# Modulated decoder layer: gated attention heads, causal convolution branch, gated feed-forward

A Trainium2 kernel in Tile, and a series of changes to it. Each change is traced through the code, then its result is given.

The kernel keeps most activations transposed, as [128 features, 512 tokens] tiles, in 67 slots of one tag `t`. Each projection weight block is loaded by SP, all but `wg` into a `raw` tile, and split by ScalarE and GpSimd into a high and a low float32r part; `mm3` then sums three matmuls per block into a PSUM bank. `ada_pair` computes the modulation columns, either on VectorE or on GpSimd and ScalarE. PSUM banks are shared out under three tags, `mm`, `at` and `cv`, and ScalarE and VectorE empty them. SP keeps its written order, the other engines may be reordered, and recorded reads and writes of each tile supply every wait that the data needs and every slot release.

## The inputs

The reference program's inputs, by name, type and shape:

~~~text
x: float32 [1, 512, 1024]
c: float32 [1, 1024]
ada_w: float32 [1, 1024, 6144]
ada_b: float32 [1, 6144]
mix_pre_g: float32 [1, 1024]
mix_post_g: float32 [1, 1024]
w_in: float32 [1, 1024, 6152]
qk_conv_w: float32 [1, 4, 2048]
qk_conv_b: float32 [1, 2048]
igate_b: float32 [1, 4]
fgate_b: float32 [1, 4]
ml_norm_g: float32 [1, 1024]
cv_dw_w: float32 [1, 31, 1024]
cv_dw_b: float32 [1, 1024]
cv_ln_g: float32 [1, 1024]
cv_ln_b: float32 [1, 1024]
w_out: float32 [1, 2048, 1024]
ffn_pre_g: float32 [1, 1024]
ffn_post_g: float32 [1, 1024]
ffn_up: float32 [1, 1024, 5632]
ffn_conv_w: float32 [1, 3, 5632]
ffn_conv_b: float32 [1, 5632]
ffn_down: float32 [1, 2816, 1024]
~~~

## The kernel

This version passes the check below.

~~~python
from contextlib import ExitStack
import numpy as np
import concourse.bass as bass
import concourse.tile as tile
from concourse import mybir
from concourse._compat import with_exitstack
from concourse.masks import make_identity
F32 = mybir.dt.float32
F32R = mybir.dt.float32r
BF16 = mybir.dt.bfloat16
AF = mybir.ActivationFunctionType
ALU = mybir.AluOpType
PSUM = bass.MemoryType.PSUM
P = 128
D = 1024
T = 512
KT = D // P
NT = T // P
H = 4
DH = 256
DFF = 2816
NF = DFF // P
CK = 31
EPS = 1e-6
SLOTS = 67
ADAS = 6
WSLOTS = 20
RAWS = 2
VEC = {}
_n = 0
for _name, _w in [
    ("ada_b", 48), ("mix_pre_g", 8), ("mix_post_g", 8), ("ffn_pre_g", 8), ("ffn_post_g", 8),
    ("ml_norm_g", 8), ("cv_dw_b", 8), ("cv_ln_g", 8), ("cv_ln_b", 8), ("qk_conv_b", 16),
    ("ffn_conv_b", 44), ("qk_conv_w", 64), ("cv_dw_w", 248), ("ffn_conv_w", 132), ("gate_b", 32),
]:
    VEC[_name] = (_n, _n + _w)
    _n += _w
NVEC = _n
@with_exitstack
def decoder_layer(ctx, tc, xT, c, adaT, vecs, w_glu, w_qko, w_v, w_g, w_out, w_up, w_down, out):
    nc = tc.nc
    V, S, G, PE = nc.vector, nc.scalar, nc.gpsimd, nc.tensor
    const = ctx.enter_context(tc.tile_pool(name="const", bufs=1))
    slots = ctx.enter_context(tc.tile_pool(name="slots", bufs=SLOTS))
    wpool = ctx.enter_context(tc.tile_pool(name="wpool", bufs=WSLOTS))
    raws = ctx.enter_context(tc.tile_pool(name="raws", bufs=RAWS))
    adas = ctx.enter_context(tc.tile_pool(name="adas", bufs=ADAS))
    small = ctx.enter_context(tc.tile_pool(name="small", bufs=6))
    psum = ctx.enter_context(tc.tile_pool(name="psum", bufs=1, space=PSUM))
    def slot(name, dt=F32):
        return slots.tile([P, T], dt, tag="t", name=name)
    def mmbank(name):
        return psum.tile([P, T], F32, tag="mm", bufs=4, name=name)
    def atbank(name):
        return psum.tile([P, T], F32, tag="at", bufs=2, name=name)
    def cvbank(name):
        return psum.tile([P, T], F32, tag="cv", bufs=2, name=name)
    ident = const.tile([P, P], F32, name="ident")
    make_identity(nc, ident)
    ones = const.tile([P, P], F32, name="ones")
    V.memset(ones, 1.0)
    tri = const.tile([P, P], F32, name="tri")
    G.affine_select(out=tri, in_=ones, pattern=[[1, P]], compare_op=ALU.is_ge, fill=0.0, base=0, channel_multiplier=-1)
    cmask = const.tile([P, P], F32, name="cmask")
    V.memset(cmask, 0.0)
    G.affine_select(out=cmask, in_=cmask, pattern=[[1, P]], compare_op=ALU.is_ge, fill=1e30, base=0, channel_multiplier=-1)
    zero = const.tile([P, 1], F32, name="zero")
    V.memset(zero, 0.0)
    mhalf = const.tile([P, NT], F32, name="mhalf")
    V.memset(mhalf, -0.5)
    ones_r = const.tile([P, 2], F32R, name="ones_r")
    V.tensor_copy(ones_r, ones[:, :2])
    vec = const.tile([P, NVEC], F32, name="vec")
    cb = const.tile([P, D], F32, name="cb")
    xt = [slot(f"x{j}") for j in range(KT)]
    for j in range(KT):
        nc.sync.dma_start(xt[j], xT[:, j, :])
    nc.sync.dma_start(cb, c.partition_broadcast(P))
    nc.sync.dma_start(vec, vecs)
    wg = const.tile([P, KT * 2 * H], F32, name="wg")
    nc.sync.dma_start(wg, w_g)
    def vcol(name, i):
        a = VEC[name][0] + i
        return vec[:, a : a + 1]
    def vcols(name, i, n):
        a = VEC[name][0] + i
        return vec[:, a : a + n]
    S.activation(cb, cb, AF.Silu)
    mod = const.tile([P, 48], F32, name="mod")
    def ada_pair(idx, engines):
        part = small.tile([P, 4], F32, tag="adap", name=f"adap{idx}")
        for i in range(4):
            r = adas.tile([P, T], F32, tag="ada", name=f"ada{idx}_{i}")
            nc.sync.dma_start(r, adaT[idx][:, i * T : (i + 1) * T])
            cc = cb[:, (i % 2) * T : (i % 2 + 1) * T]
            if engines[i // 2] == "v":
                junk = small.tile([P, T], BF16, tag="junk", bufs=1, name=f"junk{idx}_{i}")
                V.scalar_tensor_tensor(out=junk, in0=r, scalar=1.0, in1=cc, op0=ALU.mult, op1=ALU.mult, accum_out=part[:, i : i + 1])
            else:
                G.tensor_tensor(out=r, in0=r, in1=cc, op=ALU.mult)
                S.activation(r, r, AF.Copy, accum_out=part[:, i : i + 1])
        for i in range(2):
            k = 2 * idx + i
            V.scalar_tensor_tensor(out=mod[:, k : k + 1], in0=part[:, 2 * i : 2 * i + 1], scalar=part[:, 2 * i + 1 : 2 * i + 2],
                                   in1=vcol("ada_b", k), op0=ALU.add, op1=ALU.add)
    gs2 = const.tile([P, KT], F32, name="gs2")
    gp1 = const.tile([P, KT], F32, name="gp1")
    gp2 = const.tile([P, KT], F32, name="gp2")
    def w_split(src, name, pool=None, tag="w"):
        n = src.shape[1]
        pool = pool or wpool
        hi = pool.tile([P, T], F32R, tag=tag, name=f"{name}h")
        lo = pool.tile([P, T], F32R, tag=tag, name=f"{name}l")
        S.activation(hi[:, :n], src, AF.Copy)
        G.tensor_tensor(out=lo[:, :n], in0=src, in1=hi[:, :n].bitcast(F32), op=ALU.subtract)
        return hi, lo
    def w_load(view, name, pool=None, tag="w"):
        n = view.shape[1]
        r = raws.tile([P, 2048], F32, tag="raw", name=name)
        nc.sync.dma_start(r[:, :n], view)
        return [w_split(r[:, a : min(a + T, n)], f"{name}_{a}", pool, tag) for a in range(0, n, T)]
    def blk(pieces, b):
        hi, lo = pieces[b // 4]
        a = (b % 4) * P
        return hi[:, a : a + P], lo[:, a : a + P]
    def mm3(ps, a, b, start, stop):
        PE.matmul(ps, a[0], b[0], start=start, stop=False)
        PE.matmul(ps, a[0], b[1], start=False, stop=False)
        PE.matmul(ps, a[1], b[0], start=False, stop=stop)
    def colsum(acc, n, name):
        ps = atbank(name)
        for i in range(n // P):
            PE.matmul(ps[:, i : i + 1], acc[:, i * P : (i + 1) * P], ones[:, :1], start=True, stop=True)
        return ps
    def bcast(col, n, name):
        ps = atbank(name)
        for i in range(n // P):
            PE.matmul(ps[:, i * P : (i + 1) * P], col[:, i : i + 1].to_broadcast([P, P]), ident, start=True, stop=True)
        return ps
    def rms_bcast(ps, n, scale, name):
        m = n // P
        t = small.tile([P, NT], F32, tag="rt", name=f"{name}_t")
        V.tensor_scalar(out=t[:, :m], in0=ps[:, :m], scalar1=scale, scalar2=EPS, op0=ALU.mult, op1=ALU.add)
        r = small.tile([P, NT], F32, tag="rr", name=f"{name}_r")
        G.tensor_tensor(out=r[:, :m], in0=t[:, :m], in1=mhalf[:, :m], op=ALU.pow)
        return bcast(r, n, f"{name}_b")
    def rms_factor(acc, n, scale, name):
        return rms_bcast(colsum(acc, n, f"{name}_s"), n, scale, name)
    xs = atbank("rx_s")
    for j in range(KT):
        sq = slot(f"xsq{j}")
        S.activation(sq, xt[j], AF.Square)
        for tt in range(NT):
            PE.matmul(xs[:, tt : tt + 1], sq[:, tt * P : (tt + 1) * P], ones[:, :1], start=j == 0 and tt == 0, stop=j == KT - 1,
                      skip_group_check=True)
    rps = rms_bcast(xs, T, 1.0 / D, "rx")
    rb = slot("rb")
    S.activation(rb, rps, AF.Copy)
    u = [None] * KT
    def make_u(j, src, n, gs, sh, rb, hi, lo, name):
        t = slots.tile([P, T], F32, tag="t", name=f"{name}t")[:, :n]
        V.scalar_tensor_tensor(out=t, in0=src, scalar=gs, in1=rb, op0=ALU.mult, op1=ALU.mult)
        S.activation(hi, t, AF.Identity, bias=sh)
        V.scalar_tensor_tensor(out=lo, in0=t, scalar=sh, in1=hi.bitcast(F32), op0=ALU.add, op1=ALU.subtract)
    glu_ps = {}
    G0 = 8
    glu_w = {}
    def glu_weights(i):
        glu_w[i] = w_load(w_glu[i], f"wglu{i}", *((slots, "t") if i < G0 // 2 else ()))
    for j in range(KT):
        ada_pair(j, "vv")
        t1 = small.tile([P, 1], F32, tag="t1", name=f"t1_{j}")
        V.tensor_scalar(out=t1, in0=mod[:, 2 * j : 2 * j + 1], scalar1=1.0, scalar2=vcol("mix_pre_g", j), op0=ALU.add, op1=ALU.mult)
        hi, lo = slot(f"uh{j}", F32R), slot(f"ul{j}", F32R)
        make_u(j, xt[j], T, t1, mod[:, 2 * j + 1 : 2 * j + 2], rb, hi, lo, f"u{j}")
        u[j] = (hi, lo)
        if j in (0, 1, 2, 4):
            glu_weights(len(glu_w))
    tiles0 = []
    for i in range(G0):
        bank = mmbank(f"glu{i}") if i < 4 else cvbank(f"glu{i}") if i < 6 else atbank(f"glu{i}")
        tiles0.append((bank, i // 2, i % 2))
    for k in range(KT):
        for ps, pr, half in tiles0:
            mm3(ps, blk(glu_w[pr], half * KT + k), u[k], k == 0, k == KT - 1)
    for ps, pr, half in tiles0:
        glu_ps[pr, half] = ps
    cvx = [None] * KT
    def glu_gate(i):
        t = slot(f"gt{i}")
        S.activation(t, glu_ps[i, 1], AF.Tanh, scale=0.5)
        V.scalar_tensor_tensor(out=t, in0=t, scalar=1.0, in1=glu_ps[i, 0], op0=ALU.add, op1=ALU.mult)
        cvx[i] = t
    def proj(ps, pieces, off):
        for k in range(KT):
            mm3(ps, blk(pieces, off + k), u[k], k == 0, k == KT - 1)
    for i in range(G0 // 2):
        glu_gate(i)
    wgh, wgl = w_split(wg, "wg")
    gps = atbank("gates")
    for k in range(KT):
        gs = slice(k * 2 * H, (k + 1) * 2 * H)
        mm3(gps[: 2 * H, :], (wgh[:, gs], wgl[:, gs]), u[k], k == 0, k == KT - 1)
    grow = slot("grow")[: 2 * H, :]
    S.activation(grow, gps[: 2 * H, :], AF.Copy)
    gtp = atbank("gatesT")
    gv = gtp[:, : NT * 2 * H].rearrange("p (t g) -> p t g", t=NT)
    for tt in range(NT):
        PE.transpose(gv[:, tt, :], grow[:, tt * P : (tt + 1) * P], ident[: 2 * H, : 2 * H])
    gz = const.tile([P, NT, 2 * H], F32, name="gz")
    V.tensor_tensor(out=gz, in0=gv, in1=vcols("gate_b", 0, NT * 2 * H).rearrange("p (t g) -> p t g", t=NT), op=ALU.add)
    def g16(name):
        return const.tile([P, NT, H], F32, name=name)
    fpre = gz[:, :, H : 2 * H]
    fa, fe, fu, fl, fr, lf = (g16(f"g_{i}") for i in ("fa", "fe", "fu", "fl", "fr", "lf"))
    S.activation(fa, fpre, AF.Abs)
    S.activation(fe, fa, AF.Exp, scale=-1.0)
    V.tensor_scalar(out=fu, in0=fe, scalar1=1.0, scalar2=None, op0=ALU.add)
    S.activation(fl, fu, AF.Ln)
    V.reciprocal(fr, fu)
    V.scalar_tensor_tensor(out=fa, in0=fu, scalar=-1.0, in1=fe, op0=ALU.add, op1=ALU.subtract)
    V.tensor_tensor(out=fr, in0=fr, in1=fa, op=ALU.mult)
    V.tensor_tensor(out=fl, in0=fl, in1=fr, op=ALU.subtract)
    V.scalar_tensor_tensor(out=lf, in0=fpre, scalar=0.0, in1=fl, op0=ALU.min, op1=ALU.subtract)
    fps = atbank("fcum")
    fv = fps[:, : NT * H].rearrange("p (t h) -> p t h", t=NT)
    for tt in range(NT):
        for cc in range(tt + 1):
            PE.matmul(fv[:, tt, :], tri if cc == tt else ones, lf[:, cc, :], start=cc == 0, stop=cc == tt)
    Fc, ga = g16("Fc"), g16("ga")
    V.tensor_copy(Fc, fv)
    V.tensor_tensor(out=ga, in0=gz[:, :, :H], in1=Fc, op=ALU.subtract)
    aps = atbank("aT")
    for tt in range(NT):
        PE.matmul(aps[:H, tt * P : (tt + 1) * P], ga[:, tt, :], ident, start=True, stop=True)
    Mr = const.tile([H, T], F32, name="Mr")
    V.tensor_tensor_scan(out=Mr, data0=aps[:H, :], data1=zero[:H, :].to_broadcast([H, T]), initial=0.0, op0=ALU.max, op1=ALU.max)
    mps = atbank("mtok")
    mv = mps[:, : NT * H].rearrange("p (t h) -> p t h", t=NT)
    for tt in range(NT):
        PE.matmul(mv[:, tt, :], Mr[:, tt * P : (tt + 1) * P], ident[:H, :H], start=True, stop=True)
    em = g16("em")
    V.tensor_tensor(out=em, in0=Fc, in1=mv, op=ALU.add)
    S.activation(em, em, AF.Exp, scale=-1.0)
    OFF = [0, 512, 896, 1152]
    NS = [T - cc * P for cc in range(NT)]
    PLACE = [(0, 0), (1, 0), (2, 0), (1, 384)]
    def head_tiles(name, dt):
        three = [slots.tile([P, T], dt, tag="t", name=f"{name}{i}") for i in range(3)]
        return [three[s][:, a : a + n] for (s, a), n in zip(PLACE, NS)]
    E = [None] * H
    def make_E(h):
        mb = atbank(f"Mb{h}")
        PE.matmul(mb, ident[:H, h : h + 1].to_broadcast([H, P]), Mr, start=True, stop=True)
        md = slot(f"Md{h}")
        V.tensor_tensor(out=md.rearrange("p (t m) -> p t m", t=NT), in0=mb.rearrange("p (t m) -> p t m", t=NT),
                        in1=cmask[:, None, :].to_broadcast([P, NT, P]), op=ALU.add)
        E[h] = head_tiles(f"E{h}", F32)
        for cc in range(NT):
            b = ga[:, cc, h : h + 1]
            S.activation(E[h][cc][:, :P], md[:, cc * P : (cc + 1) * P], AF.Exp, bias=b, scale=-1.0)
            if cc < NT - 1:
                S.activation(E[h][cc][:, P:], mb[:, (cc + 1) * P :], AF.Exp, bias=b, scale=-1.0)
    make_E(0)
    make_E(1)
    for i in range(G0 // 2, KT):
        glu_weights(i)
        ada_pair(4 + i, "vv" if i < 6 else "gg")
        for half in range(2):
            ps = mmbank(f"glu{i}_{half}")
            proj(ps, glu_w[i], half * KT)
            glu_ps[i, half] = ps
        glu_gate(i)
    cvw = const.tile([P, CK * KT], F32, name="cvw")
    V.tensor_scalar(out=cvw, in0=vcols("cv_dw_w", 0, CK * KT), scalar1=0.5, scalar2=None, op0=ALU.mult)
    vh = [[None] * 2 for _ in range(H)]
    def make_v(hf):
        wv = []
        for q in range(2):
            wv += w_load(w_v[2 * hf + q], f"wv{hf}_{q}")
        for h in (2 * hf, 2 * hf + 1):
            for pr in range(2):
                vh[h][pr] = (slot(f"vh{h}_{pr}", F32R), slot(f"vl{h}_{pr}", F32R))
        banks = [mmbank(f"v{hf}_{tt}") for tt in range(NT)]
        for k in range(KT):
            for tt, ps in enumerate(banks):
                ts = slice(tt * P, (tt + 1) * P)
                mm3(ps, (u[k][0][:, ts], u[k][1][:, ts]), wv[k], k == 0, k == KT - 1)
        for tt, ps in enumerate(banks):
            for hh in range(2):
                hi, lo = (x[:, (tt % 2) * DH : (tt % 2 + 1) * DH] for x in vh[2 * hf + hh][tt // 2])
                src = ps[:, hh * DH : (hh + 1) * DH]
                S.activation(hi, src, AF.Copy)
                V.tensor_tensor(out=lo, in0=src, in1=hi.bitcast(F32), op=ALU.subtract)
    def conv4(ps, i, name):
        t = slot(f"{name}c")
        w = lambda tap: vcol("qk_conv_w", tap * 16 + i)
        S.activation(t, ps, AF.Identity, bias=vcol("qk_conv_b", i), scale=w(3))
        for d in range(1, 4):
            V.scalar_tensor_tensor(out=t[:, d:], in0=ps[:, : T - d], scalar=w(3 - d), in1=t[:, d:], op0=ALU.mult, op1=ALU.add)
        S.activation(t, t, AF.Silu)
        hi, lo = slot(f"{name}h", F32R), slot(f"{name}l", F32R)
        S.activation(hi, t, AF.Copy)
        V.tensor_tensor(out=lo, in0=t, in1=hi.bitcast(F32), op=ALU.subtract)
        return hi, lo
    ghalf = const.tile([P, KT], F32, name="ghalf")
    V.tensor_scalar(out=ghalf, in0=vcols("ml_norm_g", 0, KT), scalar1=0.5, scalar2=None, op0=ALU.mult)
    hy = [None] * (2 * KT)
    heads = {}
    def head_load(h):
        pieces = []
        for part in range(3):
            pieces += w_load(w_qko[3 * h + part], f"wqko{h}_{part}")
            if h and part:
                ada_pair(11 + 2 * h + part, "gg")
        heads[h] = (pieces, [], [], [])
    def head_proj(h, i):
        pieces, qs, ks, so = heads[h]
        ps = mmbank(f"qko{h}_{i}")
        proj(ps, pieces, i * KT)
        e = 2 * h + i % 2
        if i < 2:
            qs.append(conv4(ps, e, f"q{h}_{i}"))
        elif i < 4:
            ks.append(conv4(ps, 8 + e, f"k{h}_{i}"))
        else:
            t = slot(f"so{h}_{i}")
            S.activation(t, ps, AF.Tanh, scale=0.5)
            so.append(t)
    def attention(h):
        _, qs, ks, so = heads[h]
        ph, pl = head_tiles(f"ph{h}", F32R), head_tiles(f"pl{h}", F32R)
        for cc in range(NT):
            n = NS[cc]
            sp = atbank(f"s{h}_{cc}")
            for d in range(2):
                kk = tuple(x[:, cc * P : (cc + 1) * P] for x in ks[d])
                qq = tuple(x[:, cc * P :] for x in qs[d])
                mm3(sp[:, :n], kk, qq, d == 0, d == 1)
            pf = slots.tile([P, T], F32, tag="t", name=f"p{h}_{cc}")[:, :n]
            V.scalar_tensor_tensor(out=pf, in0=sp[:, :n], scalar=DH**-0.5, in1=E[h][cc], op0=ALU.mult, op1=ALU.mult)
            S.activation(ph[cc], pf, AF.Copy)
            V.tensor_tensor(out=pl[cc], in0=pf, in1=ph[cc].bitcast(F32), op=ALU.subtract)
            if cc % 2:
                yield
        ssq = small.tile([P, NT], F32, tag="ssq", name=f"ssq{h}")
        dm = small.tile([P, NT], F32, tag="dm", name=f"dm{h}")
        hn = [slot(f"hn{h}_{i}") for i in range(2)]
        for tt in range(NT):
            o = atbank(f"o{h}_{tt}")
            for cc in range(tt + 1):
                a = (tt - cc) * P
                lh, ll = ph[cc][:, a : a + P], pl[cc][:, a : a + P]
                vhi, vlo = (x[:, (cc % 2) * DH : (cc % 2 + 1) * DH] for x in vh[h][cc // 2])
                num, den = o[:, :DH], o[:, DH : DH + 2]
                last = cc == tt
                PE.matmul(num, lh, vhi, start=cc == 0, stop=False, skip_group_check=True)
                PE.matmul(num, lh, vlo, start=False, stop=False, skip_group_check=True)
                PE.matmul(den, lh, ones_r, start=False, stop=False, skip_group_check=True)
                PE.matmul(num, ll, vhi, start=False, stop=last, skip_group_check=True)
                PE.matmul(den, ll, ones_r, start=False, stop=last, skip_group_check=True)
            junk = small.tile([P, DH], F32, tag="junk2", bufs=2, name=f"junko{h}_{tt}")
            hv = hn[tt // 2][:, (tt % 2) * DH : (tt % 2 + 1) * DH]
            S.activation(junk, o[:, :DH], AF.Square, accum_out=ssq[:, tt : tt + 1])
            S.activation(dm[:, tt : tt + 1], o[:, DH : DH + 1], AF.Abs)
            S.activation(hv, o[:, :DH], AF.Copy)
            if tt in (1, 2):
                yield
        rd = small.tile([P, NT], F32, tag="rd", name=f"rd{h}")
        fac = small.tile([P, NT], F32, tag="fac", name=f"fac{h}")
        V.tensor_tensor(out=dm, in0=dm, in1=em[:, :, h], op=ALU.max)
        V.reciprocal(rd, dm)
        V.tensor_tensor(out=ssq, in0=ssq, in1=rd, op=ALU.mult)
        V.tensor_tensor(out=ssq, in0=ssq, in1=rd, op=ALU.mult)
        V.tensor_scalar(out=ssq, in0=ssq, scalar1=1.0 / DH, scalar2=EPS, op0=ALU.mult, op1=ALU.add)
        G.tensor_tensor(out=fac, in0=ssq, in1=mhalf, op=ALU.pow)
        V.tensor_tensor(out=fac, in0=fac, in1=rd, op=ALU.mult)
        for tt in range(NT):
            hv = hn[tt // 2][:, (tt % 2) * DH : (tt % 2 + 1) * DH]
            V.tensor_scalar(out=hv, in0=hv, scalar1=fac[:, tt : tt + 1], scalar2=None, op0=ALU.mult)
        yield
        for e in range(2):
            tp = atbank(f"hT{h}_{e}")
            for tt in range(NT):
                src = hn[tt // 2][:, (tt % 2) * DH + e * P : (tt % 2) * DH + (e + 1) * P]
                PE.transpose(tp[:, tt * P : (tt + 1) * P], src, ident)
            t = so[e]
            V.scalar_tensor_tensor(out=t, in0=t, scalar=1.0, in1=tp, op0=ALU.add, op1=ALU.mult)
            hi, lo = slot(f"hh{h}_{e}", F32R), slot(f"hl{h}_{e}", F32R)
            g = ghalf[:, 2 * h + e : 2 * h + e + 1]
            S.activation(hi, t, AF.Copy, scale=g)
            V.scalar_tensor_tensor(out=lo, in0=t, scalar=g, in1=hi.bitcast(F32), op0=ALU.mult, op1=ALU.subtract)
            hy[2 * h + e] = (hi, lo)
    make_v(0)
    ada_pair(12, "gg")
    head_load(0)
    for i in range(6):
        head_proj(0, i)
    for h in range(H - 1):
        head_load(h + 1)
        steps = attention(h)
        next(steps)
        for i in range(6):
            head_proj(h + 1, i)
            next(steps, None)
        if h == 0:
            make_E(2)
            make_E(3)
            make_v(1)
            ada_pair(13, "gg")
    ys = [None] * KT
    ysum = const.tile([P, T], F32, name="ysum")
    for j in range(KT):
        cp = cvbank(f"cv{j}")
        w = lambda tap: cvw[:, tap * KT + j : tap * KT + j + 1]
        S.activation(cp, cvx[j], AF.Identity, bias=vcol("cv_dw_b", j), scale=w(CK - 1))
        for d in range(1, CK):
            V.scalar_tensor_tensor(out=cp[:, d:], in0=cvx[j][:, : T - d], scalar=w(CK - 1 - d), in1=cp[:, d:], op0=ALU.mult, op1=ALU.add)
        y = cvx[j]
        S.activation(y, cp, AF.Copy)
        if j:
            G.tensor_tensor(out=ysum, in0=ys[0] if j == 1 else ysum, in1=y, op=ALU.add)
        ys[j] = y
    cs = colsum(ysum, T, "ymean")
    nm = small.tile([P, NT], F32, tag="rt", name="nm")
    V.tensor_scalar(out=nm, in0=cs[:, :NT], scalar1=-1.0 / D, scalar2=None, op0=ALU.mult)
    mb = bcast(nm, T, "ymb")
    dsum = slot("dsum")
    prev = None
    for j in range(KT):
        V.tensor_tensor(out=ys[j], in0=ys[j], in1=mb, op=ALU.add)
        sq = slot(f"ysq{j}")
        S.activation(sq, ys[j], AF.Square)
        if j:
            G.tensor_tensor(out=dsum, in0=prev if j == 1 else dsum, in1=sq, op=ALU.add)
        prev = sq
    yb = rms_factor(dsum, T, 1.0 / D, "ry")
    for j in range(KT):
        V.tensor_tensor(out=ys[j], in0=ys[j], in1=yb, op=ALU.mult)
        S.activation(ys[j], ys[j], AF.Silu, bias=vcol("cv_ln_b", j), scale=vcol("cv_ln_g", j))
        hi, lo = slot(f"yh{j}", F32R), slot(f"yl{j}", F32R)
        S.activation(hi, ys[j], AF.Copy)
        V.tensor_tensor(out=lo, in0=ys[j], in1=hi.bitcast(F32), op=ALU.subtract)
        hy[KT + j] = (hi, lo)
    V.tensor_tensor(out=gp1, in0=mod[:, 16:24], in1=vcols("mix_post_g", 0, KT), op=ALU.mult)
    for j in range(KT):
        V.tensor_scalar(out=gs2[:, j : j + 1], in0=mod[:, 24 + 2 * j : 25 + 2 * j], scalar1=1.0,
                        scalar2=vcol("ffn_pre_g", j), op0=ALU.add, op1=ALU.mult)
    HALVES = [slice(0, 256), slice(256, 512)]
    FULL = 5
    mg = [slot(f"mg{j}") for j in range(KT)]
    macc = slot("macc")
    x1acc = slot("x1acc")
    order = [*range(KT, 2 * KT), *range(KT)]
    def mix_evac(ps, n, j, ts, gp, dst, acc, name):
        S.activation(dst[j][:, ts], ps[:, :n], AF.Identity, scale=gp[:, j : j + 1])
        sq = slots.tile([P, T], F32, tag="t", name=f"{name}sq")[:, :n]
        S.activation(sq, ps[:, :n], AF.Square)
        return sq
    def add_to(acc, ts, sq, first):
        if first:
            V.tensor_copy(acc[:, ts], sq)
        else:
            V.tensor_tensor(out=acc[:, ts], in0=acc[:, ts], in1=sq, op=ALU.add)
    wo = {}
    steps = attention(H - 1)
    next(steps)
    for j in range(FULL):
        wo[j] = w_load(w_out[j], f"wo{j}")
        ps = mmbank(f"mix{j}")
        for n_, k in enumerate(order):
            if n_ % 3 == 0:
                next(steps, None)
            mm3(ps, blk(wo[j], k), hy[k], n_ == 0, n_ == 2 * KT - 1)
        sq = mix_evac(ps, T, j, slice(0, T), gp1, mg, macc, f"mix{j}")
        add_to(macc, slice(0, T), sq, j == 0)
    for j in range(FULL, KT):
        wo[j] = w_load(w_out[j], f"wo{j}", slots, "t")
    x1 = [slot(f"x1_{j}") for j in range(KT)]
    for j in range(KT):
        nc.sync.dma_start(x1[j], xT[:, j, :])
    for hf, ts in enumerate(HALVES):
        for j in range(FULL, KT):
            ps = mmbank(f"mix{j}_{hf}")
            for n_, k in enumerate(order):
                mm3(ps[:, :256], blk(wo[j], k), tuple(z[:, ts] for z in hy[k]), n_ == 0, n_ == 2 * KT - 1)
            sq = mix_evac(ps, 256, j, ts, gp1, mg, macc, f"mix{j}_{hf}")
            add_to(macc, ts, sq, False)
    u2 = [(slot(f"u2h{j}", F32R), slot(f"u2l{j}", F32R)) for j in range(KT)]
    for hf, ts in enumerate(HALVES):
        rb = rms_factor(macc[:, ts], 256, 1.0 / D, f"rm{hf}")
        for j in range(KT):
            V.tensor_tensor(out=mg[j][:, ts], in0=mg[j][:, ts], in1=rb[:, :256], op=ALU.mult)
            (V if j % 2 else G).tensor_tensor(out=x1[j][:, ts], in0=x1[j][:, ts], in1=mg[j][:, ts], op=ALU.add)
            sq = slots.tile([P, T], F32, tag="t", name=f"x1sq{j}_{hf}")[:, :256]
            S.activation(sq, x1[j][:, ts], AF.Square)
            add_to(x1acc, ts, sq, j == 0)
        rb = rms_factor(x1acc[:, ts], 256, 1.0 / D, f"rf{hf}")
        for j in range(KT):
            make_u(j, x1[j][:, ts], 256, gs2[:, j : j + 1], mod[:, 25 + 2 * j : 26 + 2 * j], rb[:, :256],
                   u2[j][0][:, ts], u2[j][1][:, ts], f"u2_{j}_{hf}")
    up_w = {}
    early = []
    for i in range(2):
        up_w[i] = w_load(w_up[i], f"wup{i}", slots, "t")
        for half in range(2):
            early.append((mmbank(f"up{i}_{half}"), i, half))
    for ts in HALVES:
        for k in range(KT):
            for ps, i, half in early:
                mm3(ps[:, ts], blk(up_w[i], half * KT + k), tuple(z[:, ts] for z in u2[k]), k == 0, k == KT - 1)
    def conv3(ps, i, name):
        t = slot(f"{name}c")
        w = lambda tap: vcol("ffn_conv_w", tap * 44 + i)
        S.activation(t, ps, AF.Identity, bias=vcol("ffn_conv_b", i), scale=w(2))
        for d in range(1, 3):
            V.scalar_tensor_tensor(out=t[:, d:], in0=ps[:, : T - d], scalar=w(2 - d), in1=t[:, d:], op0=ALU.mult, op1=ALU.add)
        return t
    f = []
    for i in range(NF):
        if i < 2:
            pa, pg = early[2 * i][0], early[2 * i + 1][0]
        else:
            pieces = w_load(w_up[i], f"wup{i}")
            both = []
            for half in range(2):
                ps = mmbank(f"up{i}_{half}")
                for k in range(KT):
                    mm3(ps, blk(pieces, half * KT + k), u2[k], k == 0, k == KT - 1)
                both.append(ps)
            pa, pg = both
        a = conv3(pa, i, f"fa{i}")
        g = conv3(pg, NF + i, f"fg{i}")
        S.activation(g, g, AF.Silu)
        V.tensor_tensor(out=a, in0=a, in1=g, op=ALU.mult)
        hi, lo = slot(f"fh{i}", F32R), slot(f"fl{i}", F32R)
        S.activation(hi, a, AF.Copy)
        V.tensor_tensor(out=lo, in0=a, in1=hi.bitcast(F32), op=ALU.subtract)
        f.append((hi, lo))
    for idx in range(20, 24):
        ada_pair(idx, "gg")
    V.tensor_tensor(out=gp2, in0=mod[:, 40:48], in1=vcols("ffn_post_g", 0, KT), op=ALU.mult)
    fg = [slot(f"fo{j}") for j in range(KT)]
    facc = slot("facc")
    pieces = []
    DFULL = 6
    def down_blk(j, k):
        b = j * NF + k
        while len(pieces) * 4 <= b:
            n = len(pieces) // 4
            r = raws.tile([P, 2048], F32, tag="raw", name=f"wd{n}")
            nc.sync.dma_start(r, w_down[n])
            for a in range(4):
                q = 4 * n + a
                where = (slots, "t") if q == DFULL * NF // 4 else (wpool, "w")
                pieces.append(w_split(r[:, a * T : (a + 1) * T], f"wd{q}", *where))
        return blk(pieces, b)
    for j in range(DFULL):
        ps = mmbank(f"dn{j}")
        for k in range(NF):
            mm3(ps, down_blk(j, k), f[k], k == 0, k == NF - 1)
        sq = mix_evac(ps, T, j, slice(0, T), gp2, fg, facc, f"dn{j}")
        add_to(facc, slice(0, T), sq, j == 0)
    for hf, ts in enumerate(HALVES):
        for j in range(DFULL, KT):
            ps = mmbank(f"dn{j}_{hf}")
            for k in range(NF):
                mm3(ps[:, :256], down_blk(j, k), tuple(z[:, ts] for z in f[k]), k == 0, k == NF - 1)
            sq = mix_evac(ps, 256, j, ts, gp2, fg, facc, f"dn{j}_{hf}")
            add_to(facc, ts, sq, False)
        rb = rms_factor(facc[:, ts], 256, 1.0 / D, f"ro{hf}")
        for j in range(KT):
            V.tensor_tensor(out=fg[j][:, ts], in0=fg[j][:, ts], in1=rb[:, :256], op=ALU.mult)
            (V if j % 2 else G).tensor_tensor(out=fg[j][:, ts], in0=fg[j][:, ts], in1=x1[j][:, ts], op=ALU.add)
            nc.sync.dma_start(out[:, j, ts], fg[j][:, ts])
def _layout(i):
    f = lambda n: np.asarray(i[n])
    c_ = np.ascontiguousarray
    w_in = f("w_in")[0]
    def cols(w, n0):
        return w[:, n0 : n0 + P].reshape(-1, P, P).transpose(1, 0, 2)
    def tiles(w, starts, per):
        blocks = [cols(w, s).reshape(P, -1) for s in starts]
        return c_(np.stack([np.concatenate(blocks[a : a + per], 1) for a in range(0, len(blocks), per)]))
    vec = lambda v: v.reshape(-1, P).T
    taps = lambda w: np.concatenate([vec(r) for r in w], 1)
    gate_b = np.concatenate([f("igate_b")[0], f("fgate_b")[0]])
    ada_order = [b * KT + j for j in range(KT) for b in (1, 0)] + [2 * KT + j for j in range(KT)]
    ada_order += [b * KT + j for j in range(KT) for b in (4, 3)] + [5 * KT + j for j in range(KT)]
    adaT = f("ada_w")[0].T.reshape(48, P, D)[ada_order]
    vecs = {
        "ada_b": vec(f("ada_b")[0])[:, ada_order],
        "gate_b": np.broadcast_to(np.tile(gate_b, NT), (P, NT * 2 * H)),
        "qk_conv_w": taps(f("qk_conv_w")[0]), "cv_dw_w": taps(f("cv_dw_w")[0]), "ffn_conv_w": taps(f("ffn_conv_w")[0]),
    }
    parts = [vecs[n] if n in vecs else vec(f(n)[0]) for n in VEC]
    qko = [(base + h * DH + e * P) for h in range(H) for base in (0, D, 3 * D) for e in range(2)]
    a0 = 4 * D + 2 * H
    wd = f("ffn_down")[0]
    down = np.concatenate([cols(wd, j * P).reshape(P, -1) for j in range(KT)], 1)
    return {
        "xT": c_(f("x")[0].T.reshape(KT, P, T).transpose(1, 0, 2)),
        "c": c_(f("c")[0]),
        "adaT": c_(adaT.reshape(24, 2, P, D).transpose(0, 2, 1, 3).reshape(24, P, 2 * D)),
        "vecs": c_(np.concatenate(parts, 1)),
        "w_glu": tiles(w_in, [a0 + b * D + j * P for j in range(KT) for b in range(2)], 2),
        "w_qko": tiles(w_in, qko, 2),
        "w_v": c_(w_in[:, 2 * D : 3 * D].reshape(2, 4, P, 2, T).transpose(3, 0, 2, 1, 4).reshape(4, P, 4 * T)),
        "w_g": c_(w_in[:, 4 * D : a0].reshape(KT, P, 2 * H).transpose(1, 0, 2).reshape(P, -1)),
        "w_out": tiles(f("w_out")[0], [j * P for j in range(KT)], 1),
        "w_up": tiles(f("ffn_up")[0], [b * DFF + j * P for j in range(NF) for b in range(2)], 2),
        "w_down": c_(down.reshape(P, 11, 2048).transpose(1, 0, 2)),
    }
def kernel(**inputs):
    import concourse.bacc as bacc
    from concourse.bass_utils import run_bass_kernel_spmd
    nc = bacc.Bacc("TRN2", target_bir_lowering=False, num_devices=1, dynamic_dma_scratch_size=1024)
    arrays, args = {}, []
    for name, a in _layout(inputs).items():
        arrays[f"in_{name}"] = a
        args.append(nc.dram_tensor(f"in_{name}", a.shape, mybir.dt.from_np(a.dtype), kind="ExternalInput").ap())
    out = nc.dram_tensor("out", (P, KT, T), F32, kind="ExternalOutput").ap()
    with tile.TileContext(nc, schedule_with_timeline_sim=True) as tc:
        with tc.manual_schedule(engines={mybir.EngineType.SP}):
            decoder_layer(tc, *args, out)
    r = run_bass_kernel_spmd(nc, [arrays], core_ids=[0])
    got = r.results[0]["out"]
    return np.ascontiguousarray(got.transpose(2, 1, 0).reshape(1, T, D))
~~~

## The check

Each version is built for the chip and then run in the instruction-level simulator with its race detector on. The run must end, and the outputs must be finite and agree with the reference within bounds. A version can fail by a data race (a PSUM bank conflict among them), a semaphore race, a deadlock, NaN or inf, wrong values, a read of memory that it has not written, or a refusal by the build. The simulator fills memory that was never written with NaN and refuses most reads of bytes that still belong to an earlier tile. Tile gives a tile its slot at its first write; tiles of one tag take their slots in the order in which the code first writes them, while other ready work may be reordered; a deadlock over slots is found when the kernel is built.

## Change 1, to the kernel above

~~~diff
--- before.py
+++ after.py
@@ -265,7 +265,7 @@
     make_E(1)
     for i in range(G0 // 2, KT):
         glu_weights(i)
-        ada_pair(4 + i, "vv" if i < 6 else "gg")
+        ada_pair(4 + i, "gg")
         for half in range(2):
             ps = mmbank(f"glu{i}_{half}")
             proj(ps, glu_w[i], half * KT)
@@ -620,7 +620,7 @@
         arrays[f"in_{name}"] = a
         args.append(nc.dram_tensor(f"in_{name}", a.shape, mybir.dt.from_np(a.dtype), kind="ExternalInput").ap())
     out = nc.dram_tensor("out", (P, KT, T), F32, kind="ExternalOutput").ap()
-    with tile.TileContext(nc, schedule_with_timeline_sim=True) as tc:
+    with tile.TileContext(nc) as tc:
         with tc.manual_schedule(engines={mybir.EngineType.SP}):
             decoder_layer(tc, *args, out)
     r = run_bass_kernel_spmd(nc, [arrays], core_ids=[0])
~~~

The change sends all four `ada_pair` calls in the later GLU loop through GpSimd and ScalarE, and drops `schedule_with_timeline_sim=True` from `TileContext`. Two things are to be checked: whether every `part` column holds its finished sum before VectorE combines it into `mod`, and whether the `adas`, `raws` and `wpool` slots are released without a circular wait under SP's fixed DMA order.

Pairs 8 to 11 send every `i` through the `else` arm. The DMA writes `r`, `G.tensor_tensor` multiplies it by `cc` in place, and `S.activation` reads it and puts the sum of 512 products into its own column through `accum_out`. `V.scalar_tensor_tensor` reads columns `2 * i` and `2 * i + 1`. Each step reads what the step before wrote, so a recorded read-after-write wait stands at each hand-over in any schedule. Both columns are finished before `mod` is written.

Per trip SP issues one `raw` load and then four `ada` loads. An `ada` slot is freed by GpSimd and ScalarE work that needs no `w` tile and no PSUM bank, so the six drain. A `raw` slot is freed by four `w_split` calls, which take eight `wpool` slots; the 20 hold `wgh`, `wgl` and two trips' 16. Those return after `proj`, which reads `u` and fills two of four `mm` banks that `glu_gate` empties. No release needs a DMA that SP issues later, so no circle forms.

Verdict: it passes the check.

Result: the version passed the check.

## Change 2, to the kernel above

~~~diff
--- before.py
+++ after.py
@@ -50,11 +50,11 @@
     def slot(name, dt=F32):
         return slots.tile([P, T], dt, tag="t", name=name)
     def mmbank(name):
-        return psum.tile([P, T], F32, tag="mm", bufs=4, name=name)
+        return psum.tile([P, T], F32, tag="mm", bufs=5, name=name)
     def atbank(name):
         return psum.tile([P, T], F32, tag="at", bufs=2, name=name)
     def cvbank(name):
-        return psum.tile([P, T], F32, tag="cv", bufs=2, name=name)
+        return psum.tile([P, T], F32, tag="cv", bufs=1, name=name)
     ident = const.tile([P, P], F32, name="ident")
     make_identity(nc, ident)
     ones = const.tile([P, P], F32, name="ones")
@@ -178,7 +178,7 @@
             glu_weights(len(glu_w))
     tiles0 = []
     for i in range(G0):
-        bank = mmbank(f"glu{i}") if i < 4 else cvbank(f"glu{i}") if i < 6 else atbank(f"glu{i}")
+        bank = mmbank(f"glu{i}") if i < 5 else cvbank(f"glu{i}") if i < 6 else atbank(f"glu{i}")
         tiles0.append((bank, i // 2, i % 2))
     for k in range(KT):
         for ps, pr, half in tiles0:
@@ -620,7 +620,7 @@
         arrays[f"in_{name}"] = a
         args.append(nc.dram_tensor(f"in_{name}", a.shape, mybir.dt.from_np(a.dtype), kind="ExternalInput").ap())
     out = nc.dram_tensor("out", (P, KT, T), F32, kind="ExternalOutput").ap()
-    with tile.TileContext(nc, schedule_with_timeline_sim=True) as tc:
+    with tile.TileContext(nc) as tc:
         with tc.manual_schedule(engines={mybir.EngineType.SP}):
             decoder_layer(tc, *args, out)
     r = run_bass_kernel_spmd(nc, [arrays], core_ids=[0])
~~~

The change gives tag `mm` five banks and `cv` one, moves the `glu4` tile to `mmbank`, and drops `schedule_with_timeline_sim=True`. Two things are to be checked: whether the eight `tiles0` accumulators, all open at once, each have a bank of their own, and whether each `cvbank` tile of the convolution loop is first written only after the previous tile's last read.

The tags hold 5, 2 and 1 banks, exactly PSUM's eight, since a `[P, T]` float32 tile fills one 2 KiB bank. `tiles0` puts `glu0` to `glu4` in `mm`, `glu5` in `cv`, and `glu6` and `glu7` in `at`. The earlier `at` tiles `rx_s` and `rx_b` have their last reads on the path to `rb`, which every `u` needs, so both banks are free. The Trainium skill page "PSUM — Partial Sum Buffer" says a first matmul clears the written-bits of its whole bank on the quadrants it writes; with one accumulator per bank, no `start` at `k == 0` disturbs another sum.

In the convolution, `cv0` follows `glu5`, whose last read is the `Tanh` in `glu_gate(2)`. Each `cp` is written by `S.activation`, updated by 30 `V.scalar_tensor_tensor` steps, and last read by `S.activation(y, cp, AF.Copy)`. That copy lands in `cvx[j]`, which already owns its slot, so it waits for no other `cv` tile. One bank serves the eight trips in turn, and the waits follow these accesses in any schedule.

Verdict: it passes the check.

Result: the version passed the check.

## Change 3, on top of change 2

~~~diff
--- before.py
+++ after.py
@@ -50,11 +50,11 @@
     def slot(name, dt=F32):
         return slots.tile([P, T], dt, tag="t", name=name)
     def mmbank(name):
-        return psum.tile([P, T], F32, tag="mm", bufs=5, name=name)
+        return psum.tile([P, T], F32, tag="mm", bufs=3, name=name)
     def atbank(name):
         return psum.tile([P, T], F32, tag="at", bufs=2, name=name)
     def cvbank(name):
-        return psum.tile([P, T], F32, tag="cv", bufs=1, name=name)
+        return psum.tile([P, T], F32, tag="cv", bufs=3, name=name)
     ident = const.tile([P, P], F32, name="ident")
     make_identity(nc, ident)
     ones = const.tile([P, P], F32, name="ones")
@@ -178,7 +178,7 @@
             glu_weights(len(glu_w))
     tiles0 = []
     for i in range(G0):
-        bank = mmbank(f"glu{i}") if i < 5 else cvbank(f"glu{i}") if i < 6 else atbank(f"glu{i}")
+        bank = mmbank(f"glu{i}") if i < 3 else cvbank(f"glu{i}") if i < 6 else atbank(f"glu{i}")
         tiles0.append((bank, i // 2, i % 2))
     for k in range(KT):
         for ps, pr, half in tiles0:
@@ -281,7 +281,7 @@
         for h in (2 * hf, 2 * hf + 1):
             for pr in range(2):
                 vh[h][pr] = (slot(f"vh{h}_{pr}", F32R), slot(f"vl{h}_{pr}", F32R))
-        banks = [mmbank(f"v{hf}_{tt}") for tt in range(NT)]
+        banks = [(mmbank if tt < 3 else atbank)(f"v{hf}_{tt}") for tt in range(NT)]
         for k in range(KT):
             for tt, ps in enumerate(banks):
                 ts = slice(tt * P, (tt + 1) * P)
@@ -504,7 +504,7 @@
     for i in range(2):
         up_w[i] = w_load(w_up[i], f"wup{i}", slots, "t")
         for half in range(2):
-            early.append((mmbank(f"up{i}_{half}"), i, half))
+            early.append(((cvbank if i else mmbank)(f"up{i}_{half}"), i, half))
     for ts in HALVES:
         for k in range(KT):
             for ps, i, half in early:
~~~

The change gives `mm` three banks and `cv` three, and moves one `tiles0` split, the fourth `make_v` bank and half of `early` to other tags. Two things are to be checked: whether every tag has as many banks as it has accumulators open at once in `tiles0` and `early`, and whether `make_v` can hold an `at` bank through its whole `k` loop.

`tiles0` takes three `mm`, three `cv` and two `at` banks from 3, 3 and 2. `early` takes two `mm` and two `cv`. Both fit. In `make_v` the fourth accumulator holds one of two `at` banks, and its `k` loop reads only `u` and `wv`, so nothing else in it waits for `at`.

What decides is the `HALVES` mix loop. Before it, tag `t` holds 32 `hy` tiles, `mg0` to `mg4`, `macc`, 24 `wo` tiles for `j` 5 to 7, and `x1_0` to `x1_4`: 67 of 67. `x1_5` waits for a release.

`mix5_0`, `mix6_0` and `mix7_0` fill the three `mm` banks. `mix_evac` first writes `mg5`, which comes after `x1_7` in tag `t`, so none of them is emptied. `mix5_1` then has no bank. Its matmuls are the last readers of the eight `wo5` tiles, and `hy` stays live until `mix7_1`. So `x1_5` waits for `wo5`, `wo5` for `mix5_1`, `mix5_1` for a bank, the bank for `mg5`, and `mg5` behind `x1_5`: a deadlock.

Verdict: it deadlocks.

Result: the version deadlocked.

~~~text
DeadlockException: Deadlock detected!
Tile x1_5_4091 (needed by I-4099, InstDMACopy from kernel.py::481) is waiting for a slot of tag 't' of pool 'slots' (bufs=67); all of that tag's slots are held by hh0_0_1989, hh0_1_1999, hh1_0_2639, hh1_1_2649, hh2_0_3082, hh2_1_3092, hh3_0_3718, hh3_1_3728, hl0_0_1990, hl0_1_2000, hl1_0_2640, hl1_1_2650, hl2_0_3083, hl2_1_3093, hl3_0_3719, hl3_1_3729, macc_3518, mg0_3510, mg1_3511, mg2_3512, mg3_3513, mg4_3514, wo5_0h_4034, wo5_0l_4035, wo5_1024h_4042, wo5_1024l_4043, wo5_1536h_4046, wo5_1536l_4047, wo5_512h_4038, wo5_512l_4039, wo6_0h_4052, wo6_0l_4053, wo6_1024h_4060, wo6_1024l_4061, wo6_15 [cut]
Tile mix5_1_4261 (needed by I-4262, InstMatmult from kernel.py::127) is waiting for a slot of tag 'mm' of pool 'psum' (bufs=3); all of that tag's slots are held by mix5_0_4102, mix6_0_4155, mix7_0_4208.
[cut]
~~~

## Change 4, on top of change 2

~~~diff
--- before.py
+++ after.py
@@ -50,7 +50,7 @@
     def slot(name, dt=F32):
         return slots.tile([P, T], dt, tag="t", name=name)
     def mmbank(name):
-        return psum.tile([P, T], F32, tag="mm", bufs=5, name=name)
+        return psum.tile([P, T], F32, tag="mm", bufs=3, name=name)
     def atbank(name):
         return psum.tile([P, T], F32, tag="at", bufs=2, name=name)
     def cvbank(name):
@@ -178,7 +178,7 @@
             glu_weights(len(glu_w))
     tiles0 = []
     for i in range(G0):
-        bank = mmbank(f"glu{i}") if i < 5 else cvbank(f"glu{i}") if i < 6 else atbank(f"glu{i}")
+        bank = mmbank(f"glu{i}") if i < 3 else cvbank(f"glu{i}") if i < 6 else atbank(f"glu{i}")
         tiles0.append((bank, i // 2, i % 2))
     for k in range(KT):
         for ps, pr, half in tiles0:
@@ -281,7 +281,7 @@
         for h in (2 * hf, 2 * hf + 1):
             for pr in range(2):
                 vh[h][pr] = (slot(f"vh{h}_{pr}", F32R), slot(f"vl{h}_{pr}", F32R))
-        banks = [mmbank(f"v{hf}_{tt}") for tt in range(NT)]
+        banks = [(mmbank if tt < 3 else atbank)(f"v{hf}_{tt}") for tt in range(NT)]
         for k in range(KT):
             for tt, ps in enumerate(banks):
                 ts = slice(tt * P, (tt + 1) * P)
@@ -504,7 +504,7 @@
     for i in range(2):
         up_w[i] = w_load(w_up[i], f"wup{i}", slots, "t")
         for half in range(2):
-            early.append((mmbank(f"up{i}_{half}"), i, half))
+            early.append(((cvbank if i else mmbank)(f"up{i}_{half}"), i, half))
     for ts in HALVES:
         for k in range(KT):
             for ps, i, half in early:
~~~

The change cuts `mm` to three banks, leaves `cv` at its current count, and moves accumulators of `tiles0`, `make_v` and `early` to `cvbank` or `atbank`. Two things are to be checked: whether an `at` bank is free for the fourth `make_v` accumulator, and whether `cv` has a bank for each of its tiles held open together in `tiles0` and in `early`.

`make_v` fills three `mm` banks and one of two `at` banks, and its `k` loop reads only `u` and `wv`, so the fourth accumulator asks for no other `at` tile.

`tiles0` puts `glu3`, `glu4` and `glu5` in `cv`, whose one bank they take in that order. Ready matmuls may run early, so `glu3` can finish and `glu_gate(1)` read it; `glu4` then takes the bank. `glu_gate(2)` reads `glu5` in its `Tanh`, and `glu4` only in the VectorE step that needs the `Tanh` output. `glu4` keeps the bank until `glu5` is complete, and `glu5` has no bank to start in. `gt3` follows `gt2` in tag `t`, so `glu6` and `glu7` also keep both `at` banks, and `gates` waits.

In `early`, `conv3` reads `up1_0` alone and frees the bank for `up1_1`. A second fault is the `HALVES` mix loop: `x1_5` finds all 67 slots taken while `mix5_0`, `mix6_0` and `mix7_0` hold all three `mm` banks. It stands after `gt2` in tag `t`, so `tiles0` deadlocks first.

Verdict: it deadlocks.

Result: the version deadlocked.

~~~text
DeadlockException: Deadlock detected!
Tile glu5_478 (needed by I-496, InstMatmult from kernel.py::127) is waiting for a slot of tag 'cv' of pool 'psum' (bufs=1); all of that tag's slots are held by glu4_477.
Tile gates_689 (needed by I-690, InstMatmult from kernel.py::127) is waiting for a slot of tag 'at' of pool 'psum' (bufs=2); all of that tag's slots are held by glu6_479, glu7_480.
Tile wv0_1_1178 (needed by I-1179, InstDMACopy from kernel.py::120) is waiting for a slot of tag 'raw' of pool 'raws' (bufs=2); all of that tag's slots are held by wglu7_1066, wv0_0_1160.
Tile glu5_1_948 (needed by I-949, InstMatmult from kernel.py::127) is waiting for a slot of tag 'mm' of pool 'psum' (bufs=3); all of that tag's slots are held by glu4_0_833, glu4_1_858, glu5_0_923.
[cut]
~~~
